# A change to a kernel

A Trainium2 kernel in raw Bass. Each change is traced through the code before it is run; then its result is given, and at the end why.

## The inputs

From the reference program:

~~~python
D_MODEL = 1024
BATCH = 1
SEQ = 512
DEPTH = 2
CTX_LEN = 256
GRID_W = 64
N_EVEN = (DEPTH + 1) // 2
N_ODD = DEPTH // 2
N_ADA = 9
D_FF = 2816
HY_WIDTH = 512
RG_WIDTH = 512
EV_IN = 3 * HY_WIDTH + 2 * RG_WIDTH
EV_MIX = HY_WIDTH + RG_WIDTH
HY_SHORT = 3
HY_EMB = 33
HY_BANDS = (HY_EMB - 1) // 2
HY_FILT_HIDDEN = 64
HY_TARGET = 1e-2
HY_DECAY_PCT_SHORT = 0.3
HY_DECAY_PCT_LONG = 1.5
HY_MAX_DECAY = math.log(HY_TARGET) / HY_DECAY_PCT_SHORT
HY_MIN_DECAY = math.log(HY_TARGET) / HY_DECAY_PCT_LONG
HY_SHIFT = 0.05
RG_CONV = 4
RG_PAD_L = 2
RG_PAD_R = 1
RG_BLOCKS = 8
RG_BLOCK_DIM = RG_WIDTH // RG_BLOCKS
RG_C = 8.0
MLA_HEADS = 16
MLA_Q_LORA = 768
MLA_KV_LORA = 256
MLA_NOPE = 64
MLA_ROPE = 32
MLA_V = 64
MLA_IN = MLA_Q_LORA + MLA_KV_LORA + MLA_ROPE
MLA_SCALE = (MLA_NOPE + MLA_ROPE) ** -0.5
ROPE_AXIS_PAIRS = MLA_ROPE // 4
ROPE_BASE = 10000.0
Q_BLOCK = 128
ALPHA = (2.0 * DEPTH) ** 0.25
BETA = (8.0 * DEPTH) ** -0.25
LN_EPS = 1e-6
RMS_EPS = 1e-6
~~~

The reference program's inputs, by name, type and shape:

~~~text
x: float32 [1, 512, 1024]
c: float32 [1, 1024]
ctx: float32 [1, 256, 1024]
c_ctx: float32 [1024]
ada_w: float32 [2, 1024, 9216]
ada_b: float32 [2, 9216]
ln_g: float32 [2, 3, 1024]
ln_b: float32 [2, 3, 1024]
ffn_w_in: float32 [2, 2, 1024, 5632]
ffn_w_out: float32 [2, 2, 2816, 1024]
ev_w_in: float32 [1, 1024, 2560]
ev_w_out: float32 [1, 1024, 1024]
hy_conv_w: float32 [1, 3, 1536]
hy_conv_b: float32 [1, 1536]
hy_filt_w1: float32 [1, 33, 64]
hy_filt_b1: float32 [1, 64]
hy_filt_w2: float32 [1, 64, 64]
hy_filt_b2: float32 [1, 64]
hy_filt_w3: float32 [1, 64, 1024]
hy_sin_freq: float32 [1, 2, 64]
hy_bias: float32 [1, 512]
rg_conv_w: float32 [1, 4, 512]
rg_conv_b: float32 [1, 512]
rg_a_w: float32 [1, 2, 8, 64, 64]
rg_a_b: float32 [1, 2, 512]
rg_x_w: float32 [1, 2, 8, 64, 64]
rg_x_b: float32 [1, 2, 512]
rg_lambda: float32 [1, 2, 512]
mla_w_in: float32 [1, 1024, 1056]
mla_q_norm: float32 [1, 768]
mla_kv_norm: float32 [1, 256]
mla_w_q_up: float32 [1, 768, 1536]
mla_w_kv_up: float32 [1, 256, 2048]
mla_w_out: float32 [1, 1024, 1024]
~~~

## The kernel

This version passes the check below. Parts that the changes do not touch are left out, as marked.

~~~python
import math
from contextlib import ExitStack
import numpy as np
import concourse.bass as bass
from concourse import mybir
P = 128
D = 1024
KC = D // P
LAT, CTX = 512, 256
TOK = LAT + CTX
SEGS = ((0, LAT), (LAT, CTX))
D_FF = 2816
# ... lines 13 to 37 left out
MH = 16
# ... lines 39 to 98 left out
def build(nc, A, out):
# ... lines 100 to 133 left out
    CG = sb("CG", [P, NCOEF + 1, KC, 2])
# ... lines 135 to 216 left out
    PAIRS = MH // 2
    VALL = sb("VALL", [P, PAIRS, 2, TB, 2, VD], F32R, at=h_at)
    OHI = [sb(f"OHI{i}", [P, LAT], F32R, at=h_at + 6144 * i) for i in range(PAIRS)]
    OLO = [sb(f"OLO{i}", [P, LAT], F32R, at=h_at + 6144 * i + 2048) for i in range(PAIRS)]
# ... lines 221 to 231 left out
    O32 = [place("O320", [P, LAT])] + [sb(f"O32{i}", [P, LAT], F32, at=h_at + 6144 * (i - 1) + 4096) for i in range(1, PAIRS)]
# ... lines 233 to 235 left out
    PR = [place(f"PR{z}", [P, TOK]) for z in range(2)]
# ... lines 237 to 240 left out
    STAT = [place(f"STAT{z}", [P, 4]) for z in range(2)]
# ... lines 242 to 281 left out
    s_pe, s_max, s_nb, s_exp, s_inv, s_norm, t_pe, pt_hi, pt_lo, av_pe, o_tmp, o_add = (
        sem(n) for n in ("s_pe", "s_max", "s_nb", "s_exp", "s_inv", "s_norm", "t_pe", "pt_hi", "pt_lo", "av_pe", "o_tmp", "o_add"))
# ... lines 284 to 357 left out
    def _(sp):
# ... lines 359 to 478 left out
        for i in range(1, PAIRS):
# ... lines 480 to 490 left out
    def _(pool):
# ... lines 492 to 590 left out
        for i in range(PAIRS):
            more = i + 1 < PAIRS
            pool.wait_ge(wk_ok, min(i + 2, PAIRS))
# ... lines 594 to 605 left out
            if more:
                keys_low(2 * i + 2)
                if i + 2 < PAIRS:
                    key_weights(i + 2)
                queries(2 * i + 2)
        heads_low(PAIRS - 1)
    @block.scalar
    def _(act):
# ... lines 614 to 617 left out
        act.activation(SPL[:, 1, :], SPL[:, 0, :], ACT.Exp, scale=-1.0).then_inc(spl, 1)
# ... lines 619 to 622 left out
        def ada_take(n):
# ... lines 624 to 626 left out
            act.activation(ADAP[:, :], PS[3][:, 0:D // 4], ACT.Copy).then_inc(ada_row, 1)
# ... lines 628 to 630 left out
        def spectra_take(n):
            for v in range(2):
# ... lines 633 to 635 left out
                act.activation(KOUT[:, n % 2, v, :], PS[4 + 2 * (n % 2) + v][:, :], ACT.Copy).then_inc(f_spec, 1)
# ... lines 637 to 642 left out
        def h_make(j, s, m, e):
# ... lines 644 to 646 left out
            act.activation(H32[:, e % 2, 0:n], X[:, m, lo:lo + n], ACT.Identity, bias=CB[:, j, m, s:s + 1],
                           scale=CG[:, j, m, s:s + 1]).then_inc(ln_h32, 1)
            act.wait_ge(ln_h32, e + 1)
            act.activation(HHI[:, m, lo:lo + n], H32[:, e % 2, 0:n], ACT.Copy).then_inc(h_hi, 1)
# ... lines 651 to 657 left out
        def split_hi(slot, half, q, i, wait_pe):
# ... lines 659 to 661 left out
            act.activation(WHI[slot][:, 1024 * half:1024 * half + 1024], RAW[raw_slot(q)][:, :],
                           ACT.Copy).then_inc(hi_done, 1)
# ... lines 664 to 703 left out
        def layernorm(name, S, banks=(0, 3), j=0, last=False):
            p = plan[name]
            for s in range(S):
                lo, n = SEGS[s]
                act.wait_ge(ln_pe, 2 * p.ln + s + 1)
                act.activation(MU[:, lo:lo + n], PS[banks[s]][:, 0:n], ACT.Copy, scale=1.0 / D).then_inc(ln_mu, 1)
# ... lines 710 to 712 left out
            for s in range(S):
                lo, n = SEGS[s]
                act.wait_ge(ln_pe, 2 * p.ln + S + s + 1)
                act.activation(RSTD[:, lo:lo + n], PS[banks[s]][:, 0:n], ACT.Sqrt, bias=EPS[:, 0:1],
                               scale=1.0 / D).then_inc(ln_std, 1)
# ... lines 718 to 721 left out
        def even_mixer():
# ... lines 723 to 730 left out
            for u in range(10):
# ... lines 732 to 744 left out
                for s in range(2):
                    for half in range(2):
# ... lines 747 to 751 left out
                        else:
# ... lines 753 to 755 left out
                            act.activation(PAD[k % 3][:, LAG + lo:LAG + lo + n], src, ACT.Copy).then_inc(mx_taken, 1)
            for t in range(TB):
                act.wait_ge(ut_pe, t + 1)
                act.activation(UT[:, t, :], PS[4 + t % 4][:, :], ACT.Copy).then_inc(ut_ok, 1)
# ... lines 760 to 763 left out
            for n in range(2 * HC):
# ... lines 765 to 780 left out
                act.activation(AA[n % 2][:, :], RR[n % 2][:, :], ACT.Exp, scale=SPL[:, 6, col:col + 1]).then_inc(r_exp, 1)
                act.activation(TH[n % 2][:, :], RR[n % 2][:, :], ACT.Tanh, scale=SPL[:, 7, col:col + 1]).then_inc(r_tanh, 1)
# ... lines 783 to 803 left out
        def odd_mixer():
            p = plan["mla_in"]
            def in_split(u):
# ... lines 807 to 809 left out
                for half in range(1 if u == 1 else 2):
# ... lines 811 to 813 left out
                        continue
                    act.wait_ge(raw_in[raw_slot(q)], raw_value(q))
                    act.wait_ge(pe["B"], base)
                    for n, (src, dst) in enumerate(KR_PARTS(RAW[raw_slot(q)], WHI["B"])):
                        x = act.activation(dst, src, ACT.Copy)
                    x.then_inc(hi_done, 1)
            in_split(1)
            for u in range(5):
                slot, b = "AB"[u % 2], 3 * (u % 2)
                if u + 2 < 5:
                    in_split(u + 2)
                if u == 1:
                    act.wait_ge(pe["B"], p.B + 2)
                    act.activation(KRT[NOPE:QD, LAT:TOK], PS[5][0:ROPE, 0:CTX], ACT.Copy).then_inc(m_taken, 1)
                    continue
                for s in range(2 if u == 0 else 1):
                    lo, n = SEGS[s]
                    for half in range(2):
                        src = PS[b + half][:, 0:LAT] if s == 0 else PS[b + 2][:, CTX * half:CTX * half + CTX]
                        group = {0: (half + 1, 3), 2: (4 + half, 0), 3: (3 + half, 0), 4: (6 + half, 0)}[u][s]
                        act.wait_ge(pe[slot], (p.A, p.B)[u % 2] + group)
                        dst = KV[:, half, lo:lo + n] if u == 0 else QC[:, 2 * (u - 2) + half, :]
                        act.activation(dst, src, ACT.Copy).then_inc(m_taken, 1)
            for e, (T, chunks, lo, n, rs, width) in enumerate(RMS):
                act.wait_ge(m_taken, 5 if e < 2 else 11)
                if e:
                    act.wait_ge(mr_pe, e)
                for c in range(chunks):
                    act.activation(SQQ[:, c, 0:n], T[:, c, lo:lo + n], ACT.Square).then_inc(mr_sq, 1)
                act.wait_ge(mr_pe, e + 1)
                act.activation(rs[:, lo:lo + n], PS[6 + e % 2][:, 0:n], ACT.Sqrt, bias=EPS[:, 0:1], scale=1.0 / width)\
                    .then_inc(mr_std, 1)
            act.wait_ge(v_in, 16 * KVC)
            act.activation(WVH[:, :, :], VRAW[:, :, :], ACT.Copy).then_inc(v_hi, 1)
            for e, (T, chunks, lo, n, rs, width) in enumerate(RMS[:2]):
                for c in range(chunks):
                    act.wait_ge(mr_n, e * KVC + c + 1)
                    act.activation(KVH[:, c, lo:lo + n], T[:, c, lo:lo + n], ACT.Copy).then_inc(mr_hi, 1)
            for t in range(2 * TB):
                if 0 <= t - 2 < QC_:
                    act.wait_ge(mr_n, 2 * KVC + t - 1)
                    act.activation(QNH[:, t - 2, :], QC[:, t - 2, :], ACT.Copy).then_inc(mr_hi, 1)
                act.wait_ge(v_pe, t + 1)
                act.activation(VALL[:, 4 * (t % 2):4 * (t % 2) + 4, :, t // 2, 0, :],
                               PS[t % 4][:, :].rearrange("p (i z n) -> p i z n", i=4, z=2), ACT.Copy).then_inc(v_th, 1)
            act.wait_ge(kr, 1)
            act.wait_ge(m_taken, 5)
            for to in (0, ROPE, QD):
                act.activation(KRT[to:to + ROPE, :], KRT[NOPE:QD, :], ACT.Copy).then_inc(krp, 1)
            act.wait_ge(krp, 5)
            act.wait_ge(v_pe, 2 * TB)
            act.activation(KH[0][NOPE:P, :], KRT[NOPE:P, :], ACT.Copy).then_inc(krp, 1)
            act.activation(KH[1][0:NOPE, :], KRT[0:NOPE, :], ACT.Copy).then_inc(krp, 1)
            def weights_main(h):
                act.wait_ge(wr_in[h % 2], 16 * (h // 2 + 1))
                if h >= 2:
                    act.wait_ge(q_pe, h - 1)
                for src, _, n, to in MAIN[h % 2]:
                    x = act.activation(WQH[h % 2][:, :, to:to + n], WRAW[h % 2][:, :, src:src + n], ACT.Copy)
                x.then_inc(wq_main, 1)
            def keys_take(i, piece):
                lo, n = SEGS[piece]
                act.wait_ge(k_pe, 2 * i + piece + 1)
                if i >= 1:
                    act.wait_ge(k_lo, 2 * i)
                act.activation(K32[:, lo:lo + n], PS[7][:, 0:n], ACT.Copy).then_inc(k_ev, 1)
            def keys_high(h):
                rows = slice(NOPE * (h % 2), NOPE * (h % 2) + NOPE)
                act.wait_ge(k_ev, 2 * (h // 2) + 2)
                if h >= 2:
                    act.wait_ge(s_pe, QT_ * (h - 1))
                act.activation(KH[h % 2][rows, :], K32[rows, :], ACT.Copy).then_inc(k_hi, 1)
            def probs(g):
                act.wait_ge(s_nb, g + 1)
                if g >= 2:
                    act.wait_ge(t_pe, g - 1)
                act.activation(PR[g % 2][:, :], SC_(g), ACT.Exp, bias=STAT[g % 2][:, 1:2], scale=SCALE,
                               accum_out=STAT[g % 2][:, 2:3]).then_inc(s_exp, 1)
            def turned(g):
                act.wait_ge(t_pe, g + 1)
# ... lines 894 to 899 stand in the diff
                    act.wait_ge(o_add, e - 1)
                act.activation(TMPO[e % 2][:, :], PS[6][VD:P, CTX * (e % 2):CTX * (e % 2) + CTX], ACT.Copy).then_inc(o_tmp, 1)
            def heads_high(i):
                act.wait_ge(o_add, 4 * i + 4)
                act.activation(OHI[i][:, :], O32[i][:, :], ACT.Copy).then_inc(och_hi, 1)
            b = plan["mla_out"]
            weights_main(0)
            keys_take(0, 0)
            keys_take(0, 1)
            keys_high(0)
            weights_main(1)
            for i in range(PAIRS):
                more = i + 1 < PAIRS
# ... lines 913 to 920 stand in the diff
                        keys_take(i + 1, s - 2)
                    if s == 0:
                        keys_high(2 * i + 1)
                    if s == 4 and i:
                        heads_high(i - 1)
                    if more:
                        if s == 0:
                            weights_main(2 * i + 2)
                        if s == 4:
                            keys_high(2 * i + 2)
                        if s == 2:
                            weights_main(2 * i + 3)
                    elif s == 5:
                        act.wait_ge(q_pe, MH)
                        for half in range(2):
                            split_hi("A", half, b.q + half, 0, b.A)
            turned(8 * PAIRS - 1)
            for e in range(4 * PAIRS - 2, 4 * PAIRS):
                out_low(e)
            heads_high(PAIRS - 1)
            act.wait_ge(s_pe, QT_ * MH)
            act.wait_ge(o_add, 2 * MH)
            for u in range(1, 4):
                for half in range(2):
                    split_hi("AB"[u % 2], half, b.q + 2 * u + half, 0, (b.A, b.B)[u % 2] + 2 * (u // 2))
        odd_mixer()
        first_unit("ffn3")
        layernorm("ln4", 1, (6,), j=5)
        ffn("ffn3", 1, 0)
        layernorm("final", 1, (0,), last=True)
        for t in range(LAT // P):
            for half in range(2):
                act.wait_ge(fin_tr, 2 * t + half + 1)
                act.activation(OUT[:, t, 512 * half:512 * half + 512], PS[2 + (2 * t + half) % 4][:, :], ACT.Copy).then_inc(fin_cp, 1)
    @block.vector
    def _(dve):
        dve.memset(AG[:, 0, :], ALPHA).then_inc(coef_ok, 1)
        dve.memset(AB[:, 0, :], 0.0).then_inc(coef_ok, 1)
        for t in range(VT):
            dve.wait_ge(tr_done, t + 1)
            dve.tensor_copy(VECS[:, t * P:(t + 1) * P], PS[t % 2][:, 0:P]).then_inc(tr_taken, 1)
        def x_take(m):
            tr = plan["x"].tr
            dve.wait_ge(tr_done, tr + 2 * m + 1)
            dve.tensor_copy(X[:, m, 0:LAT], PS[2 * (m % 2)][:, 0:LAT]).then_inc(tr_taken, 1)
            dve.wait_ge(tr_done, tr + 2 * m + 2)
            dve.tensor_copy(X[:, m, LAT:TOK], PS[2 * (m % 2) + 1][:, 0:CTX]).then_inc(tr_taken, 1)
        for m in range(KC):
            x_take(m)
        TURN = 2 * math.pi
        C1 = 6.28125
        C2 = float(np.array(np.array(TURN - C1, np.float32).view(np.uint32) & np.uint32(0xFFFFF000), np.uint32).view(np.float32))
        C3 = TURN - C1 - C2
        MAGIC = 1.5 * 2.0 ** 23
        PI = float(np.nextafter(np.float32(math.pi), np.float32(0)))
        nf = [0]
        def fl(ins):
            nf[0] += 1
            ins.then_inc(f_dve, 1)
            dve.wait_ge(f_dve, nf[0])
        dve.wait_ge(flt_in, 16 * 8)
        for n in range(2):
            dve.wait_ge(f_pe, n + 1)
            for s in range(2):
                lo, w = SEGS[s]
                fl(dve.tensor_scalar(FZ[:, lo:lo + w], PS[4 + s][0:FH, 0:w], FVEC[:, n:n + 1], FVEC[:, 2 + n:3 + n],
                                     ALU.add, ALU.mult))
            fl(dve.tensor_scalar(FN[:, :], FZ[:, :], 1.0 / TURN, MAGIC, ALU.mult, ALU.add))
            fl(dve.tensor_scalar(FN[:, :], FN[:, :], -MAGIC, None, ALU.add))
            for cst in (C1, C2, C3):
                fl(dve.scalar_tensor_tensor(FZ[:, :], FN[:, :], -cst, FZ[:, :], ALU.mult, ALU.add))
            fl(dve.tensor_scalar(FZ[:, :], FZ[:, :], -PI, PI, ALU.max, ALU.min))
        dve.wait_ge(tab_in, 16 * 7)
        for t in range(TB):
            dve.wait_ge(f_pe, 2 + 2 * (t + 1))
            if t:
                dve.wait_ge(f_filt, 2 * t)
            for v in range(2):
                dve.tensor_tensor(HF_[:, v, :], PS[4 + 2 * (t % 2) + v][:, :], WINT[:, t, v, :], ALU.mult).then_inc(f_win, 1)
            dve.wait_ge(f_win, 2 * (t + 1))
            dve.tensor_tensor(FILT[:, t, 0, :], HF_[:, 1, :], HF_[:, 0, :], ALU.add).then_inc(f_filt, 1)
            dve.tensor_tensor(FILT[:, t, 1, :], HF_[:, 1, :], HF_[:, 0, :], ALU.subtract).then_inc(f_filt, 1)
        ns = [2]
        def sl(ins):
            ns[0] += 1
            ins.then_inc(spl, 1)
            dve.wait_ge(spl, ns[0])
        dve.wait_ge(spl, 2)
        sl(dve.tensor_scalar(SPL[:, 2, :], SPL[:, 1, :], 2.0, None, ALU.add))
        sl(dve.reciprocal(SPL[:, 3, :], SPL[:, 2, :]))
        sl(dve.tensor_tensor(SPL[:, 2, :], SPL[:, 1, :], SPL[:, 3, :], ALU.mult))
        sl(dve.tensor_tensor(SPL[:, 3, :], SPL[:, 2, :], SPL[:, 2, :], ALU.mult))
        sl(dve.tensor_scalar(SPL[:, 4, :], SPL[:, 3, :], 1.0 / 17, 1.0 / 15, ALU.mult, ALU.add))
        for o in (13, 11, 9, 7, 5, 3, 1):
            sl(dve.tensor_tensor(SPL[:, 4, :], SPL[:, 4, :], SPL[:, 3, :], ALU.mult))
            sl(dve.tensor_scalar(SPL[:, 4, :], SPL[:, 4, :], 1.0 / o, None, ALU.add))
        sl(dve.tensor_tensor(SPL[:, 4, :], SPL[:, 4, :], SPL[:, 2, :], ALU.mult))
        sl(dve.tensor_scalar(SPL[:, 5, :], VECS[:, VEC["rg_lambda"][0]:VEC["rg_lambda"][0] + 2 * HC], -1.0, 0.0, ALU.mult, ALU.max))
        sl(dve.scalar_tensor_tensor(SPL[:, 5, :], SPL[:, 4, :], 2.0, SPL[:, 5, :], ALU.mult, ALU.add))
# ... lines 1020 to 1366 left out
        def odd_mixer():
            p = plan["mla_in"]
            def in_split(u):
                slot = "AB"[u % 2]
                for half in range(1 if u == 1 else 2):
                    q = p.q + MLA_HALF[u] + half
                    if u != 1:
                        split_lo(slot, half, q, 0)
                        continue
                    dve.wait_ge(hi_done, q + 1)
                    for (src, hi), (_, lo) in zip(KR_PARTS(RAW[raw_slot(q)], WHI["B"]), KR_PARTS(RAW[raw_slot(q)], WLO["B"])):
                        x = dve.tensor_tensor(lo, src, hi.bitcast(F32), ALU.subtract)
                    x.then_inc(lo_done, 1)
            in_split(1)
            in_split(2)
            residual("ln3", 2, 4)
            dve.wait_ge(rot_in, 32)
            dve.wait_ge(pe["B"], p.B + 1)
            dve.tensor_tensor(KRT[NOPE:QD, 0:LAT], PS[3][0:ROPE, :], ROT[1][0:ROPE, :], ALU.mult).then_inc(krp, 1)
            dve.tensor_tensor(KR2[NOPE:QD, :], PS[3][ROPE:2 * ROPE, :], ROT[1][ROPE:2 * ROPE, :], ALU.mult).then_inc(krp, 1)
            in_split(3)
            in_split(4)
            dve.wait_ge(krp, 2)
            dve.tensor_tensor(KRT[NOPE:QD, 0:LAT], KRT[NOPE:QD, 0:LAT], KR2[NOPE:QD, :], ALU.add).then_inc(kr, 1)
            qn, kvn = VEC["mla_q_norm"][0], VEC["mla_kv_norm"][0]
            def rms_scale(e):
                T, chunks, lo, n, rs, width = RMS[e]
                dve.wait_ge(mr_std, e + 1)
                dve.reciprocal(rs[:, lo:lo + n], rs[:, lo:lo + n]).then_inc(mr_rs, 1)
                dve.wait_ge(mr_rs, e + 1)
            def rms_norm(e, c):
                T, chunks, lo, n, rs, width = RMS[e]
                g = VECS[:, (kvn if e < 2 else qn) + c:(kvn if e < 2 else qn) + c + 1]
                dve.scalar_tensor_tensor(T[:, c, lo:lo + n], T[:, c, lo:lo + n], g, rs[:, lo:lo + n],
                                         ALU.mult, ALU.mult).then_inc(mr_n, 1)
            def rms_low(e, c):
                T, chunks, lo, n, rs, width = RMS[e]
                dve.wait_ge(mr_hi, e * KVC + c + 1)
                dst, hi = (KVL_[:, c, lo:lo + n], KVH[:, c, lo:lo + n]) if e < 2 else (QNL[:, c, :], QNH[:, c, :])
                dve.tensor_tensor(dst, T[:, c, lo:lo + n], hi.bitcast(F32), ALU.subtract).then_inc(mr_lo, 1)
            for e in range(2):
                rms_scale(e)
                for c in range(KVC):
                    rms_norm(e, c)
            dve.wait_ge(v_hi, 1)
            dve.tensor_tensor(WVL[:, :, :], VRAW[:, :, :], WVH[:, :, :].bitcast(F32), ALU.subtract).then_inc(v_lo, 1)
            for e in range(2):
                for c in range(KVC):
                    rms_low(e, c)
            rms_scale(2)
            for t in range(2 * TB):
                if t < QC_:
                    rms_norm(2, t)
                if 0 <= t - 3 < QC_:
                    rms_low(2, t - 3)
                v = VALL[:, 4 * (t % 2):4 * (t % 2) + 4, :, t // 2, :, :]
                dve.wait_ge(v_th, t + 1)
                dve.tensor_tensor(v[:, :, :, 1, :], PS[t % 4][:, :].rearrange("p (i z n) -> p i z n", i=4, z=2),
                                  v[:, :, :, 0, :].bitcast(F32), ALU.subtract).then_inc(v_tl, 1)
            for z, rows in enumerate((slice(NOPE, P), slice(0, NOPE))):
                dve.wait_ge(krp, 6 + z)
                dve.tensor_tensor(KLO[z][rows, :], KRT[rows, :], KH[z][rows, :].bitcast(F32), ALU.subtract).then_inc(kr, 1)
            def rotate(h):
                dve.wait_ge(q_pe, h + 1)
                if h >= 2:
                    dve.wait_ge(q_lo, h - 1)
                dve.tensor_tensor(QT[h % 2][:, :], PS[7][:, :], ROT[h % 2][:, :], ALU.mult).then_inc(q_rot, 1)
            def turned(g):
                dve.wait_ge(pt_hi, g + 1)
                at = slice(P * (g % 2), P * (g % 2) + P)
                dve.tensor_tensor(PTL[(g // 2) % 2][:, :, at], TR_, PTH[(g // 2) % 2][:, :, at].bitcast(F32),
                                  ALU.subtract).then_inc(pt_lo, 1)
            def out_sum(e):
                h = e // 2
                rows, cols = slice(VD * (h % 2), VD * (h % 2) + VD), slice(CTX * (e % 2), CTX * (e % 2) + CTX)
                dve.wait_ge(o_tmp, e + 1)
                dve.tensor_tensor(O32[h // 2][rows, cols], PS[6][0:VD, cols], TMPO[e % 2][:, :], ALU.add).then_inc(o_add, 1)
            b = plan["mla_out"]
            rotate(0)
            for i in range(PAIRS):
                more = i + 1 < PAIRS
# ... lines 1448 to 1455 stand in the diff
                    dve.tensor_scalar(st[:, 1:2], st[:, 0:1], -SCALE, None, ALU.mult).then_inc(s_nb, 1)
                    if g >= 2:
# ... lines 1458 to 1465 stand in the diff
                        rotate(2 * i + 2)
                    if s == 6 and not more:
                        for half in range(2):
# ... lines 1469 to 1475 stand in the diff
            proj_accumulate("mla_out", 1, 4, "ffn3")
        odd_mixer()
        layernorm("ln4", 1, 5)
        residual("ln4", 1, 5)
        ffn("ffn3", 1, 5, 0, 0, None)
        layernorm("final", 1, 6)
    @block.tensor
    def _(te):
        te.wait_ge(const_ok, 6)
        te.wait_ge(vin_in, 16 * len(vec_pieces()))
        for t in range(VT):
            if t >= 2:
                te.wait_ge(tr_taken, t - 1)
            r = min(P, VROWS - t * P)
            te.transpose(PS[t % 2][:, 0:r], VIN[0:r, t, :], ID[0:r, 0:r]).then_inc(tr_done, 1)
        te.wait_ge(xin_in, 16 * TOK // P)
        for m in range(KC):
            for s in range(2):
                lo, n = SEGS[s]
                e = plan["x"].tr + 2 * m + s
                te.wait_ge(tr_taken, e - 3 if m >= 2 else VT)
                for t in range(n // P):
                    x = te.transpose(PS[2 * (m % 2) + s][:, t * P:(t + 1) * P],
                                     XIN[:, lo // P + t, m * P:(m + 1) * P], ID[:, :])
                x.then_inc(tr_done, 1)
        te.wait_ge(flt_in, 16 * 8)
        for n in range(2):
            if n:
                te.wait_ge(f_sin, 1)
            for s in range(2):
                lo, w = SEGS[s]
                x = te.matmul(PS[4 + s][0:FH, 0:w], (FW1, FW2)[n][:, :], (FEATS, FS)[n][:, lo:lo + w], start=True, stop=True)
            x.then_inc(f_pe, 1)
        te.wait_ge(f_sin, 2)
        for t in range(TB):
            if t >= 2:
                te.wait_ge(f_win, 2 * (t - 1))
            for v in range(2):
                te.matmul(PS[4 + 2 * (t % 2) + v][:, :], FS[:, t * P:(t + 1) * P], FW3[:, v * HY:(v + 1) * HY],
                          start=True, stop=True).then_inc(f_pe, 1)
        def spectra(n):
            k, b = FREQ[n]
            T, blocks, t0 = (FWDL, LB, 0) if k == 0 else (FWDC, CB_, LB)
            if n < 2:
                te.wait_ge(f_win, 2 * TB)
            else:
                te.wait_ge(f_spec, 2 * (n - 1))
            te.wait_ge(f_filt, 2 * TB)
            for v in range(2):
                for t in range(blocks):
                    x = te.matmul(PS[4 + 2 * (n % 2) + v][:, :], T[:, b, t, v, :], FILT[:, t0 + t, v, :],
                                  start=(t == 0), stop=(t == blocks - 1))
                x.then_inc(f_pe, 1)
        te.wait_ge(tab_in, 16 * 7)
        for n in range(NF):
            spectra(n)
        def ada_products(n, ks=range(KC)):
            if ks[0] == 0 and not (isinstance(n, int) and n == 0):
                te.wait_ge(ada_row, n)
            for k in ks:
                slot = k % ADA_RING
                te.wait_ge(ada_in[slot], 16 * (2 * n + k // ADA_RING + 1))
                for j in range(4):
                    x = te.matmul(PS[3][32 * j:32 * j + 32, 0:D // 4], SC[:, k, :],
                                  ADA[slot][:, j * D // 4:(j + 1) * D // 4], start=(k == 0), stop=(k == KC - 1))
                    if k == KC - 1 and j == 3:
                        x.then_inc(ada_sum, 1)
                    elif j == 3:
                        x.then_inc(ada_used, 1)
        def ada_columns(n):
            te.wait_ge(ada_row, n + 1)
            if not (isinstance(n, int) and n == 0):
                te.wait_ge(mod_ok, n)
            for q in range(2):
                te.transpose(PS[4][:, q * P:(q + 1) * P], ADAP[:, q * P:(q + 1) * P], ID[:, :])\
                    .then_inc((ada_used, ada_tr)[q], 1)
        te.wait_ge(cond_ok, 2)
        te.wait_ge(tr_taken, plan["ada_first"].tr)
        te.wait_ge(f_spec, 2 * NF)
        for g in range(ADA_FIRST):
# ... lines 1556 to 1754 left out
        def odd_mixer():
# ... lines 1756 to 1796 left out
                    te.wait_ge(v_tl, t - 3)
                product(PS[t % 4][:, :], [(KVH[:, k, tok], KVL_[:, k, tok]) for k in range(KVC)], None,
                        lambda k: WVH[:, k, cols], lambda k: WVL[:, k, cols]).then_inc(v_pe, 1)
            def query_part(h, third):
                z = h % 2
                if third == 0:
                    te.wait_ge(wq_ok, h + 1)
                    te.wait_ge(k_ev, 2 * ((h + 1) // 2) + 2 if z == 0 else h + 1)
                    if h:
                        te.wait_ge(q_rot, h)
                for k in range(2 * third, 2 * third + 2):
                    te.matmul(PS[7][:, :], WQH[z][:, k, :], QNH[:, k, :], start=(k == 0), stop=False)
                    te.matmul(PS[7][:, :], WQH[z][:, k, :], QNL[:, k, :], start=False, stop=False)
                    x = te.matmul(PS[7][:, :], WQL[z][:, k, :], QNH[:, k, :], start=False, stop=(k == QC_ - 1))
                if third == 2:
                    x.then_inc(q_pe, 1)
            def key_part(i, piece):
                lo, n = SEGS[piece]
                if piece == 0:
                    te.wait_ge(wk_ok, i + 1)
                    if i:
                        te.wait_ge(q_rot, 2 * i)
                else:
                    te.wait_ge(k_ev, 2 * i + 1)
                product(PS[7][:, 0:n], [(WKH[:, k, :], WKL[:, k, :]) for k in range(KVC)], None,
                        lambda k: KVH[:, k, lo:lo + n], lambda k: KVL_[:, k, lo:lo + n]).then_inc(k_pe, 1)
            def scores(g):
                h, t = g // QT_, g % QT_
                z = h % 2
                if t == 0:
                    te.wait_ge(q_lo, h + 1)
                    te.wait_ge(k_lo, h + 1)
                if g >= 2:
                    te.wait_ge(s_exp, g - 1)
                tok = slice(P * t, P * t + P)
                for lo, n in SEGS:
                    x = product(SC_(g)[:, lo:lo + n], [(QH[z][:, tok], QLO[z][:, tok])], None,
                                lambda k: KH[z][:, lo:lo + n], lambda k: KLO[z][:, lo:lo + n])
                x.then_inc(s_pe, 1)
            def turn(g):
                te.wait_ge(s_norm, g + 1)
                if g:
                    te.wait_ge(pt_lo, g)
                for t in range(TB):
                    x = te.transpose(TR_[:, t, :], PR[g % 2][:, t * P:(t + 1) * P], ID[:, :])
                x.then_inc(t_pe, 1)
            def outputs(e, n):
                h = e // 2
                if n == 0:
                    te.wait_ge(pt_hi, 2 * e + 2)
                    if e >= 1:
                        te.wait_ge(o_add, e)
                else:
                    te.wait_ge(pt_lo, 2 * e + 2)
                out = PS[6][:, CTX * (e % 2):CTX * (e % 2) + CTX]
                part = (PTH, PTL)[n][e % 2]
                for t in range(TB):
                    x = te.matmul(out, VALL[:, h // 2, h % 2, t, :, :].rearrange("p a n -> p (a n)"), part[:, t, :],
                                  start=(n == 0 and t == 0), stop=(n == 1 and t == TB - 1))
                if n:
                    x.then_inc(av_pe, 1)
            te.wait_ge(kr, 3)
            te.wait_ge(mr_lo, 2 * KVC + QC_)
            key_part(0, 0)
            key_part(0, 1)
            for third in range(3):
                query_part(0, third)
            query_part(1, 0)
            for i in range(PAIRS):
                more = i + 1 < PAIRS
                for s in range(8):
                    g = 8 * i + s
                    if g >= 2:
                        turn(g - 2)
                    scores(g)
                    if s in (0, 1):
                        query_part(2 * i + 1, s + 1)
                    if more and s in (2, 3):
                        key_part(i + 1, s - 2)
                    if more and s in (4, 5, 6):
# ... lines 1877 to 1889 stand in the diff
        ffn("ffn3", 1, 0)
        layernorm("final", 1, (0,))
        te.wait_ge(fin_x, KC)
        for t in range(LAT // P):
            for half in range(2):
                e = 2 * t + half
                if e >= 4:
                    te.wait_ge(fin_cp, e - 3)
                for m in range(4):
                    x = te.transpose(PS[2 + e % 4][:, m * P:(m + 1) * P], X[:, 4 * half + m, t * P:(t + 1) * P], ID[:, :])
                x.then_inc(fin_tr, 1)
    stack.close()
_INS = ("x", "c", "ctx", "c_ctx", "ada_w", "ada_b", "ln_g", "ln_b", "ffn_w_in", "ffn_w_out", "ev_w_in", "ev_w_out",
        "hy_conv_w", "hy_conv_b", "hy_filt_w1", "hy_filt_b1", "hy_filt_w2", "hy_filt_b2", "hy_filt_w3", "hy_sin_freq",
        "hy_bias", "rg_conv_w", "rg_conv_b", "rg_a_w", "rg_a_b", "rg_x_w", "rg_x_b", "rg_lambda", "mla_w_in",
        "mla_q_norm", "mla_kv_norm", "mla_w_q_up", "mla_w_kv_up", "mla_w_out")
def kernel(**inputs):
    import numpy as _np
    import concourse.bacc as _bacc
    from concourse import mybir as _mybir
    from concourse.bass_utils import run_bass_kernel_spmd as _run
    nc = _bacc.Bacc("TRN2", target_bir_lowering=False, num_devices=1)
    arrays, args = {}, {}
    tables = constants()
    for name in _INS + tuple(tables):
        a = _np.ascontiguousarray(tables[name] if name in tables else inputs[name])
        arrays[f"in_{name}_dram"] = a
        args[name] = nc.dram_tensor(f"in_{name}_dram", a.shape, _mybir.dt.from_np(a.dtype), kind="ExternalInput").ap()
    out = nc.dram_tensor("out_dram", (1, LAT, D), _mybir.dt.float32, kind="ExternalOutput").ap()
    build(nc, args, out)
    r = _run(nc, [arrays], core_ids=[0])
    return r.results[0]["out_dram"]
~~~

## The check

Each version is built for the chip and then run in the instruction-level simulator with its race detector on. The run must end, and the outputs must be finite and agree with the reference within bounds. A version can fail by a data race, a semaphore race, a deadlock, NaN or inf, wrong values, a read of memory that it has not written, or a refusal by the build. The simulator fills memory that was never written with NaN and refuses most reads of bytes that still belong to an earlier tile.

## Change 1, to the kernel above

~~~diff
--- before.py
+++ after.py
@@ -894,6 +894,9 @@
                 if g >= 4:
                     act.wait_ge(av_pe, g // 2 - 1)
                 act.activation(PTH[(g // 2) % 2][:, :, P * (g % 2):P * (g % 2) + P], TR_, ACT.Copy).then_inc(pt_hi, 1)
+            def normalise(g):
+                act.wait_ge(s_inv, g + 1)
+                act.activation(PR[g % 2][:, :], PR[g % 2][:, :], ACT.Copy, scale=STAT[g % 2][:, 3:4]).then_inc(s_norm, 1)
             def out_low(e):
                 act.wait_ge(av_pe, e + 1)
                 if e >= 2:
@@ -913,8 +916,10 @@
                 for s in range(8):
                     g = 8 * i + s
                     probs(g)
-                    if s % 2 == 0 and g >= 4:
-                        out_low((g - 4) // 2)
+                    if g:
+                        normalise(g - 1)
+                    if s % 2 and g >= 5:
+                        out_low((g - 5) // 2)
                     if g:
                         turned(g - 1)
                     if more and s in (2, 3):
@@ -1448,8 +1453,8 @@
                 for s in range(8):
                     g = 8 * i + s
                     st = STAT[g % 2]
-                    if s % 2 and g >= 5:
-                        out_sum((g - 5) // 2)
+                    if s % 2 == 0 and g >= 6:
+                        out_sum((g - 6) // 2)
                     dve.wait_ge(s_pe, g + 1)
                     dve.tensor_reduce(st[:, 0:1], SC_(g), mybir.AxisListType.X, ALU.max).then_inc(s_max, 1)
                     dve.wait_ge(s_max, g + 1)
@@ -1458,8 +1463,6 @@
                         turned(g - 2)
                     dve.wait_ge(s_exp, g + 1)
                     dve.reciprocal(st[:, 3:4], st[:, 2:3]).then_inc(s_inv, 1)
-                    dve.wait_ge(s_inv, g + 1)
-                    dve.tensor_scalar(PR[g % 2][:, :], PR[g % 2][:, :], st[:, 3:4], None, ALU.mult).then_inc(s_norm, 1)
                     if s == 1:
                         rotate(2 * i + 1)
                     if s == 6 and more:
@@ -1469,7 +1472,7 @@
                             split_lo("A", half, b.q + half, 0)
             turned(8 * PAIRS - 2)
             turned(8 * PAIRS - 1)
-            for e in (4 * PAIRS - 2, 4 * PAIRS - 1):
+            for e in range(4 * PAIRS - 3, 4 * PAIRS):
                 out_sum(e)
             for half in range(2):
                 split_lo("B", half, b.q + 2 + half, 0)
@@ -1877,13 +1880,13 @@
                         query_part(2 * i + 2, s - 4)
                     if more and s == 7:
                         query_part(2 * i + 3, 0)
-                    if g >= 3:
-                        outputs((g - 3) // 2, (g - 3) % 2)
+                    if g >= 4:
+                        outputs((g - 4) // 2, (g - 4) % 2)
             turn(8 * PAIRS - 2)
             turn(8 * PAIRS - 1)
-            outputs(4 * PAIRS - 2, 1)
-            for n in range(2):
-                outputs(4 * PAIRS - 1, n)
+            for e in (4 * PAIRS - 2, 4 * PAIRS - 1):
+                for n in range(2):
+                    outputs(e, n)
             project("mla_out", 1, 2, kk, lambda k, s: te.wait_ge(och_lo, k + 1), evac, 2, (OHI, OLO))
         odd_mixer()
         layernorm("ln4", 1, (6,))
~~~

### Trace

1. The diff, hunk by hunk.
- ACT, new `normalise(g)`: waits `s_inv`, scales `PR[g % 2]` in place by `STAT[g % 2][:, 3:4]`, increments `s_norm`.
- ACT loop: adds `normalise(g - 1)` for g ≥ 1; `out_low` moves from even steps at index (g-4)//2 to odd steps at (g-5)//2.
- DVE loop: `out_sum` moves from odd steps at (g-5)//2 to even steps at (g-6)//2.
- DVE loop: the own-engine wait on `s_inv` and the `tensor_scalar` that incremented `s_norm` are removed.
- DVE tail: `out_sum` now covers 29, 30, 31 instead of 30, 31.
- PE loop and tail: `outputs` lags by 4 instead of 3; the tail issues e = 30 and 31 with both n. Bank 6, `PTH`, `PTL`, `av_pe` are involved.

2. Legality of the new instruction. It is an ACT Copy from `PR` to `PR`, F32, [128, 768], with a [P, 1] scale. The Trainium skill, "ScalarE: Activation LUTs", gives scale as an immediate or per-partition pointer. `PR` and `STAT` come from the same `place` helper that ACT already uses in `probs`. No new allocation appears. Legal on the printed lines.

3. Does `normalise(g-1)` read finished data? Its scale comes from `dve.reciprocal(st[:, 3:4], st[:, 2:3]).then_inc(s_inv, 1)`, and the wait is `s_inv >= g` for argument g-1. That reciprocal followed `dve.wait_ge(s_exp, g)`, so `probs(g-1)` had completed its write of `PR`. For g = 1 the values are `s_exp` 1, then `s_inv` 1, then `s_norm` 1. Both operands are ordered.

4. Can a later write hit `STAT[..][:, 3:4]` while `normalise` reads it? Reciprocal(g) shares its slot with `normalise(g-2)`. It waits `s_exp >= g+1`; `probs(g)` waits `t_pe >= g-1`; `turn(g-2)` waits `s_norm >= g-1`, the completion of `normalise(g-2)`. The same chain protects `PR[g % 2]` against `probs(g)`. At g = 10: `s_norm` 9, `t_pe` 9, `s_exp` 11. Ordered by completions, not by queue position.

5. Does the new loop order make a cycle in the middle? Take g = 7. ACT runs `probs(7)`, `normalise(6)` (DVE step 6), `out_low(1)` (`av_pe >= 2`), `turned(6)` (`t_pe >= 7`).
- PE step 7: `turn(5)` needs `s_norm` 6 from ACT step 6, and `pt_lo` 5 from DVE step 6; `scores(7)`; `outputs(1, 1)` needs `pt_lo` 4 from DVE step 5. So `av_pe` reaches 2.
- PE step 8 opens with `turn(6)`, needing `s_norm` 7 from ACT step 7, issued ahead of `turned(6)`, and `pt_lo` 6 from DVE step 7, whose `pt_hi` 6 comes from ACT step 6.
- DVE step 8 opens with `out_sum(1)`, needing `o_tmp` 2 from ACT step 7. PE step 8 `outputs(2, 0)` needs `o_add` 2 from that sum and `pt_hi` 6.
No cycle closes here.

6. First trips: g = 4 runs `outputs(0, 0)` with `pt_hi >= 2`; g = 5 runs `outputs(0, 1)` and then `out_low(0)`; g = 6 runs `out_sum(0)`. These match. `turned(4)` in ACT step 5 waits `av_pe >= 1`, reached by `outputs(0, 1)` in PE step 5, so `PTH[0]` is free. DVE's write of `PTL[0]` follows `pt_hi` 5, which carries that wait.

7. Can bank 6 collide, since the skill's "PSUM — Partial Sum Buffer" page forbids two engines in one bank and quadrant? `outputs(e, 0)` waits `o_add >= e`, so `out_sum(e-1)` and the earlier `out_low(e-1)` are done. `out_low(e)` waits for `av_pe >= e+1`, and `out_sum(e)` for `o_tmp >= e+1`. The accesses go in turn. `TMPO` reuse is held by `o_add >= e-1`.

8. `heads_high(i-1)` at s = 4 waits `o_add >= 4i`. For i = 1, g = 12, the needed sum is e = 3, issued by DVE at g = 2·3+6 = 12, at the head of the step. It needs `out_low(3)` at ACT g = 11, before g = 12. The wait can be met.

9. Counts of the moved pieces at the end, PAIRS = 8, g to 63. `out_low` in the loop reaches (63-5)//2 = 29, tail 30 and 31: 32 in all. `out_sum` reaches (62-6)//2 = 28, tail 29 to 31: 32. `outputs` reaches argument 59, that is (29, 1), tail (30, 0) to (31, 1): complete.

10. Is `normalise` complete too? Its only call is `if g: normalise(g - 1)` with g = 1..63, so its arguments are 0..62, 63 increments. After the loop the ACT code reads `turned(8 * PAIRS - 1)`, then `out_low(e)` for 30 and 31, then `heads_high(PAIRS - 1)`. None calls `normalise(63)`, and no hunk touches that tail. The removed DVE line gave one `s_norm` per g, 64 in all; nothing replaces the last one.

11. Follow it on PE. `turn(8 * PAIRS - 2)` is `turn(62)`, waits `s_norm >= 63`, and passes. `turn(8 * PAIRS - 1)` is `turn(63)`, with `te.wait_ge(s_norm, g + 1)`, that is 64. The value stays 63. ACT's `turned(63)` waits `t_pe >= 64`, reached only by `turn(63)`. DVE's `turned(63)` waits `pt_hi >= 64`, reached only by ACT's. All three engines stop. Left-out lines do not change in the diff. The passing kernel already had all 64 `s_norm` increments from DVE, and its per-g waits rely on them one for one, so no hidden incrementer is indicated.

12. Ranking: the moved accesses in steps 3 to 8 close by completion waits, and no race or bad value appears before the tail. The missing `normalise(63)` is certain on every schedule and stops the attention tail before `mla_out`. The forecast is a deadlock with PE waiting for `s_norm` to reach 64.

Verdict before the run: it deadlocks (chance of passing: 2 in 100).

### Result

The version deadlocked.

~~~text
DeadlockException: Deadlock detected!
simulate(): machine quiescent with 18 timeline(s) still parked — deadlock:
  core 0 I-1394: parked on SemWait { wait: SyncWait { sync_type: semaphore, id: 226, ant_name: Some("och_hi"), wait_mode: sem_ge_imm, wait_value: Some(8), wait_reg: None }, receive_overhead_ns: 35 }
  core 0 I-14365: parked on SemWait { wait: SyncWait { sync_type: semaphore, id: 219, ant_name: Some("s_norm"), wait_mode: sem_ge_imm, wait_value: Some(64), wait_reg: None }, receive_overhead_ns: 12 }
  core 0 I-3627: parked on SemWait { wait: SyncWait { sync_type: semaphore, id: 220, ant_name: Some("t_pe"), wait_mode: sem_ge_imm, wait_value: Some(64), wait_reg: None }, receive_overhead_ns: 4 }
  core 0 I-6728: parked on SemWait { wait: SyncWait { sync_type: semaphore, id: 221, ant_name: Some("pt_hi"), wait_mode: sem_ge_imm, wait_value: Some(64), wait_reg: None }, receive_overhead_ns: 7 }
[cut]
~~~

## Trying a fix

Steps 10 and 11 found it: I-14365 waits for s_norm 64, I-3627 for t_pe 64 and I-6728 for pt_hi 64, while och_hi 8 at I-1394 is downstream; the message is cut. ACT's tail must supply normalise(63) before turned(63).

~~~diff
--- before.py
+++ after.py
@@ -940,4 +940,5 @@
                         for half in range(2):
                             split_hi("A", half, b.q + half, 0, b.A)
+            normalise(8 * PAIRS - 1)
             turned(8 * PAIRS - 1)
             for e in range(4 * PAIRS - 2, 4 * PAIRS):
~~~

The added call waits for s_inv 64, which DVE's last reciprocal supplies, and brings s_norm to 64 before ACT's turned(63), so turn(63) can run. The tail then alternates: out_sum(29) frees outputs(30, 0), and out_low(30) with out_sum(30) frees outputs(31, 0). All counts reach 32 and 64. What remains is a second fault hidden behind the stop, in the tail or in left-out lines; the printed waits show none. Chance of passing: 93 in 100.

The patched version passed the check.

The run confirms that one `normalise(8 * PAIRS - 1)` ahead of `turned(8 * PAIRS - 1)` lets the program end with values in bounds; the patched version was not run on a chip. The patch cures the fault: the last tile is now scaled as well as signalled. It gives up no part of the change. A `tensor_scalar` on VectorE for g = 63 alone, behind its wait for `s_inv` and after `turned(8 * PAIRS - 2)`, could also mend it, but would take back part of the move. Placed in step 63 with only the wait for `s_inv`, its increment could come before that of `normalise(62)` and let `turn(62)` pass too early.

## Why change 1 failed

The decisive rule comes from the code: `turn(g)` runs `te.wait_ge(s_norm, g + 1)`, so every g needs its own increment. Before the change, VectorE's `tensor_scalar(...).then_inc(s_norm, 1)` stood in the same step as `reciprocal` and ran once for each g, the last included.

A chip would hang too (not run). The wait has no remaining increment in the program, and the Trainium skill's "Debugging Trainium Hangs" names unsatisfiable semaphore waits as a cause of kernel hangs.

The trace in hindsight. The forecast was right. Steps 10 and 11 decided it, and both hold.

The result settles the doubt of step 11 about a hidden incrementer: `s_norm` did not reach 64. Step 11 had inferred its absence from the passing kernel's one-for-one count, with the left-out lines unseen. The result also supports step 5, since reaching the wait for 64 means that the earlier `turn` calls were passed. The pass of the patched version bears out steps 3 to 9 as far as the check goes: with the missing call in place, no race, wrong value or second stop showed.

To carry over. When a per-step instruction moves to another engine and runs one step late there (`f(g - 1)` under `if g`), count its calls against the highest wait value on its semaphore and look for the final call after the loop, ahead of whatever depends on it.
